# A change to a kernel

A Trainium2 kernel in raw Bass. Each change is traced through the code before it is run; then its result is given, and at the end why.

## The inputs

From the reference program:

~~~python
D_MODEL = 1024
BATCH = 1
SEQ = 512
DEPTH = 2
CHUNK = 64
Q_BLOCK = 128
EPS = 1e-6
MLA_HEADS = 6
MLA_Q_RANK = 256
MLA_KV_RANK = 128
MLA_NOPE = 64
MLA_ROPE = 32
MLA_V = 64
ROPE_THETA = 10000.0
DIFF_HEADS = 6
DIFF_QK = 32
DIFF_V = 2 * DIFF_QK
CH_HEADS = 4
CH_HD = 64
CH_LEFT = 8
CH_BAND = (CH_LEFT + 1) * CHUNK
REL_MAX = 256
N_REL = REL_MAX + CHUNK
MLA_WIDTH = MLA_HEADS * MLA_V
DIFF_WIDTH = DIFF_HEADS * DIFF_V
CH_WIDTH = CH_HEADS * CH_HD
MIX_WIDTH = MLA_WIDTH + DIFF_WIDTH + CH_WIDTH
IN_MLA = MLA_Q_RANK + MLA_KV_RANK + MLA_ROPE
IN_DIFF = 2 * DIFF_HEADS * 2 * DIFF_QK + DIFF_HEADS * DIFF_V
IN_CH = 3 * CH_WIDTH
IN_WIDTH = IN_MLA + IN_DIFF + IN_CH
D_FF = 2816
CONV_W = 3
DEPTH_2 = 1
N_HEADS_ATTN = 8
HEAD_DIM = 64
D_ATTN = N_HEADS_ATTN * HEAD_DIM
D_SSM = D_MODEL // 2
SSM_GROUP = 16
N_SSM_GROUPS = D_SSM // SSM_GROUP
SSM_STATE = 64
DT_MIN = 1e-3
DT_MAX = 1e-1
N_EXPERT_GROUPS = 4
EXPERTS_PER_GROUP = 8
TOP_K = 2
D_EXPERT = D_MODEL // 4
def setup_inputs(seed=0):
    out = dict(first_inputs(seed))
    for name, value in second_inputs(seed + 1).items():
        if name != "x":
            out[name + "_2"] = value
    return out
def setup_inputs(seed=0):
    import zlib
    import numpy as np
    out = dict(_drawn_inputs(seed))
    spreads = {}
    factors = {'mla_q_norm': 3.001,
     'mla_kv_norm': 2.957,
     'diff_norm': 3.172,
     'mla_out_norm': 2.887,
     'chunk_out_norm': 4.49,
     'norm_mix_g_2': 2.827,
     'q_norm_g_2': 7.855,
     'k_norm_g_2': 5.667,
     'ssm_A_re_2': 64.0,
     'ssm_B_im_2': 2.765,
     'ssm_C_re_2': 2.673,
     'b_router_group_2': 29.057,
     'b_router_expert_2': 8.0,
     'ssm_C_im_2': 2.835,
     'norm_ffn_g_2': 3.905}
    for name, (base, spread) in spreads.items():
        noise = np.random.default_rng([zlib.crc32(name.encode()), seed]).standard_normal(out[name].shape)
        drawn = base * np.exp(spread * noise) if base else spread * noise
        out[name] = __import__('jax').numpy.asarray(drawn.astype(out[name].dtype))
    for name, factor in factors.items():
        out[name] = (out[name] * factor).astype(out[name].dtype)
    return out
~~~

## The kernel

This version passes the check below. Parts that the changes do not touch are left out, as marked.

~~~python
import math
from contextlib import ExitStack
import concourse.bass as bass
from concourse import mybir
F32 = mybir.dt.float32
F32R = mybir.dt.float32r
I32 = mybir.dt.int32
ALU = mybir.AluOpType
ACT = mybir.ActivationFunctionType
AX_X = mybir.AxisListType.X
P = 128
T = 512
D = 1024
KD = D // P
NQ = T // P
LAYERS = 2
EPS = 1e-6
Q_RANK, KV_RANK, NOPE, ROPE, MLA_H, MLA_V = 256, 128, 64, 32, 6, 64
# ... lines 19 to 21 left out
JF = D_FF // P
MLA_SCALE = (NOPE + ROPE) ** -0.5
DIFF_SCALE = DIFF_QK ** -0.5
CH_SCALE = CH_HD ** -0.5
MASKED = -1e30
VCOLS = DIFF_H * DIFF_V + CH_H * CH_HD
SLOT = 2 * KD * P
RING = 3
FEATURE_BLOCKS = 7
TOKEN_BLOCKS = 3
BLOCKS_PROJ = FEATURE_BLOCKS + TOKEN_BLOCKS
BLOCKS_MLA = 2
BLOCKS_OUT = 4
BLOCKS_FFN_IN = JF
BLOCKS_FFN_OUT = 2 * KD
BLOCK_MLA = BLOCKS_PROJ
BLOCK_OUT = BLOCK_MLA + BLOCKS_MLA
BLOCK_FFN_IN = BLOCK_OUT + BLOCKS_OUT
BLOCK_FFN_OUT = BLOCK_FFN_IN + BLOCKS_FFN_IN
LAYER_BLOCKS = BLOCK_FFN_OUT + BLOCKS_FFN_OUT
assert LAYER_BLOCKS % RING == 0
BODY = 2 * RING
OUT_BUFFER = [n % 3 if n < BLOCKS_FFN_OUT - 2 else n % 2 for n in range(BLOCKS_FFN_OUT)]
ACTS_FIRST = 19
SPLIT_FFN = BLOCKS_PROJ + BLOCKS_OUT
SPLIT_OUT = SPLIT_FFN + JF
SPLITS = SPLIT_OUT + BLOCKS_FFN_OUT
H_HIGH_AT = 33
IN_WORK = H_HIGH_AT - JF - 6
# ... lines 51 to 61 left out
PAR_W = _at
# ... lines 63 to 100 left out
BETWEEN = {n - 1: ("token", n // NQ, n % NQ) for n in range(TOKEN_BLOCKS * NQ)}
BETWEEN.update({13 + 2 * n: name for n, name in enumerate(SMALL)})
assert 13 + 2 * SMALL.index(("uq", MLA_H - 1)) < FIRST_MLA - 4 and TOKEN_BLOCKS * NQ < 13
def attention_order():
    order = [BETWEEN[-1]]
    scored = 0
    for t in range(NPB + VALUE_LAG + NQ):
# ... lines 108 to 112 left out
        if 0 <= pair < PAIRS and kc < NQ:
            order.append(("heads", pair, kc))
        if LAG <= t < NPB + LAG:
            order.append(("turn", t - LAG))
# ... lines 117 to 137 stand in the diff
X_PARTS = 4
def squares_at(i, k, part=0):
    return SQUARES_AT[i] + ((2 * k + 1 - part) if i == FINAL else k) + 1
# ... lines 141 to 147 stand in the diff
    if n < BLOCK_MLA:
        return "token", n - FEATURE_BLOCKS, NQ - 1
    if n < BLOCK_OUT:
# ... lines 151 to 156 left out
def block_words(n):
    if n == FEATURE_BLOCKS + 2:
        return KD * P
    if n == BLOCK_MLA:
        return 2 * MLA_H * P
    if n == BLOCK_MLA + 1:
        return 2 * MLA_H * MLA_V
    if n >= BLOCK_FFN_OUT:
        return JF // 2 * P
    return SLOT
FH, FD = 8, 64
SSM = D // 2
SG, SC, SN = 32, 16, 64
# ... lines 170 to 221 left out
def attention2_order():
    order = []
# ... lines 224 to 280 left out
def fixed(p):
    return isinstance(p, int) and p < STEPS
# ... lines 283 to 290 stand in the diff
    with ExitStack() as ctx:
        def sb(name, shape, dt=F32):
            return ctx.enter_context(nc.sbuf_tensor(name, shape, dt))
        def sem(name):
            return ctx.enter_context(nc.semaphore(name))
        def second_names(*parts):
            with ExitStack() as place:
                return [place.enter_context(nc.sbuf_tensor(name, shape, dt)) for name, shape, dt in parts]
        x = sb("x", [P, KD, T])
        w_low, ring = [None] * RING, [None] * RING
# ... lines 301 to 304 left out
        par = sb("par", [P, PAR_W])
# ... lines 306 to 312 left out
        rstd = sb("rstd", [P, 2, T])
# ... lines 314 to 316 left out
        (h_low,) = second_names(("h_low", [P, KD, T], F32R))
        h = sb("h", [P, KD, T])
        (w_low[0],) = second_names(("w_low0", [P, SLOT], F32R))
        ring[0] = sb("ring0", [P, SLOT])
        (experts,) = second_names(("experts", [P, EXPERT_SLOTS * EXPERT_WORDS], F32))
        w_high = second_names(("before_w_high", [P, 6 * T], F32), *[(f"w_high{n}", [P, SLOT], F32R) for n in range(2)])[1:]
# ... lines 323 to 328 stand in the diff
        trig = extra[:, 4 * T:5 * T]
        pos_i = extra[:, 5 * T:6 * T].bitcast(I32)
        tmp = [extra[:, (2 + EXTRA_PROBS + n) * T:(3 + EXTRA_PROBS + n) * T] for n in range(4)]
        dist = extra[:, (6 + EXTRA_PROBS) * T:]
        h_high = second_names(("before_h_high", [P, H_HIGH_AT * T], F32), ("h_high", [P, KD, T], F32R))[1]
        h2_high, *mid_high, _, us_split, ys_split, mixed_both = second_names(
            ("h2_high", [P, KD, T], F32R), ("mid_high0", [P, SLOT], F32R), ("mid_high1", [P, SLOT], F32R), ("before_us", [P, 4 * T], F32),
            ("us_split", [P, SLOT], F32R), ("ys_split", [P, SLOT], F32R), ("mixed_both", [P, 2 * KD, T], F32R))
        act_low, _, act_high_first = second_names(
            ("act_low", [P, JF, T], F32R), ("between", [P, 6 * T], F32), ("act_high_first", [P, IN_WORK, T], F32R))
        tail = second_names(("before_tail", [P, 44 * T - 2 * NQ * P - 256], F32), ("tail", [P, 2 * NQ * P + 256], F32))[1]
        work = sb("work", [P, 22 * 1024])
        used = [0]
        def part(words):
            used[0] += words
            assert used[0] <= 22 * 1024
            return work[:, used[0] - words:used[0]]
# ... lines 346 to 377 left out
        act_high += [rstd_high[:]] + [h_high[:, n, :] for n in range(JF - EARLY)]
        sum_tiles = [work[:, (JF + 1 + n) * T:(JF + 2 + n) * T] for n in range(5)]
        table_tmp = [work[:, (41 + n) * T:(42 + n) * T] for n in range(3)]
# ... lines 381 to 386 stand in the diff
            if i == FFN2:
                return late_square[:, 0:T], (late_square[:, T:2 * T], rstd[:, 0, :])
            if part:
                return rstd[:, 0, :], (sum_tiles[3], sum_tiles[4])
# ... lines 391 to 453 left out
        bank = [ctx.enter_context(nc.psum_tensor(f"bank{b}", [P, T], F32)) for b in range(8)]
        def c(name, n=None):
            lo, hi = CON[name]
            return con[:, lo:hi] if n is None else con[:, lo + n:lo + n + 1]
# ... lines 458 to 460 left out
        def g(name, n):
            lo = PAR[name][0]
            return par[:, lo + n:lo + n + 1]
        pe_done = sem("pe_done")
# ... lines 465 to 474 left out
        par_in = sem("par_in")
# ... lines 476 to 479 left out
        squares = sem("squares")
# ... lines 481 to 486 stand in the diff
        mla_rstd = sem("mla_rstd")
# ... lines 488 to 510 left out
        h_split = sem("h_split")
        w_rounded = sem("w_rounded")
        w_split = sem("w_split")
# ... lines 514 to 519 left out
        ffn_act = sem("ffn_act")
# ... lines 521 to 597 left out
        def _(sp):
# ... lines 599 to 604 left out
            def load(l, n, src):
                if n >= RING:
                    sp.wait_ge(pe_done, done(l, *last_use(n - RING)))
                else:
                    sp.wait_ge(pe_done, done(l, *last_use(n - RING + LAYER_BLOCKS)) - PER_LAYER)
                sp.dma_start(ring[n % RING][:, 0:block_words(n)], src).then_inc(arrived[n % RING], 16)
            for l in range(LAYERS):
                if l:
                    sp.wait_ge(ffn_act, l * JF)
                sp.dma_start(par[:], a["par"][l]).then_inc(par_in, 16)
                for n in range(RING):
                    load(l, n, a["w_feature"][l * FEATURE_BLOCKS + n])
                if l == 0:
                    sp.dma_start(con2[:], a["con2"]).then_inc(con2_in, 16)
                if l:
# ... lines 620 to 638 left out
                with sp.Fori(1, JF // RING) as r:
                    for s in range(RING):
                        sp.wait_ge(pe_done, r * (2 * RING) + (done(l, "ffn_in", s, 1) - 2 * RING))
                        slot = (BLOCK_FFN_IN + s) % RING
                        sp.dma_start(ring[slot][:], a["w_ffn_in"][l * JF + r * RING + s]).then_inc(arrived[slot], 16)
                for n in range(JF // RING * RING, JF):
                    load(l, BLOCK_FFN_IN + n, a["w_ffn_in"][l * JF + n])
                for n in range(BLOCKS_FFN_OUT):
                    load(l, BLOCK_FFN_OUT + n, a["w_ffn_out"][l * BLOCKS_FFN_OUT + n])
            def load2(n, src):
                if n >= RING:
                    sp.wait_ge(pe_done, done2(*last_use2(n - RING)))
                else:
                    sp.wait_ge(pe_done, done(LAYERS - 1, *last_use(n - RING + LAYER_BLOCKS)))
                sp.dma_start(ring[n % RING][:], src).then_inc(arrived[n % RING], 16)
            load2(B2_U, a["w2_in"][0])
            sp.wait_ge(pe_done, done(LAYERS - 1, *last_use(B2_S - RING + LAYER_BLOCKS)))
# ... lines 656 to 734 left out
        def _(pe):
            order = []
            def finish(ins, *name):
                order.append(name)
                return ins.then_inc(pe_done, 1)
            def weights(l, n):
                pe.wait_ge(arrived[n % RING], l * (LAYER_BLOCKS // RING * 16) + 16 * (n // RING + 1))
                return ring[n % RING]
            def keep_busy(dst, count):
                for _ in range(count):
                    pe.matmul(dst[:], c("ones"), con[:, 0:T], start=True, stop=True)
            def norm_sum(i, dst, *name, part=0, idle=None):
                acc, pair = square_tiles(i, part)
                pe.wait_ge(summed, sums_at(i, KD - 2, part))
                pe.matmul(dst[:], c("ones"), acc, start=True, stop=False)
                if idle is not None:
                    keep_busy(idle, 1)
                pe.wait_ge(squares, squares_at(i, KD - 1, part))
                finish(pe.matmul(dst[:], c("ones"), pair[(KD - 1) % 2], start=False, stop=True), *name)
# ... lines 754 to 767 stand in the diff
                    pe.matmul(dst, high[:, at], h_low[:, k, :], start=False, stop=False)
                    return pe.matmul(dst, low[:, at], h_high[:, k, :], start=False, stop=p == KD - 1)
                def first_two(i, n0, slot, names, b0=0):
                    pe.wait_ge(w_split, l * SPLITS + (n0 + 1))
                    for p, k in enumerate(TILE_ORDER[i]):
                        pe.wait_ge(h_split, l * (3 * KD) + (i * KD + p + 1))
                        for s in range(2):
# ... lines 775 to 807 stand in the diff
                for k in range(2):
                    ins = pe.matmul(bank[4][:], c("ones"), sq3[:, k, :], start=k == 0, stop=k == 1)
                finish(ins, "sum_q", 0)
                pe.wait_ge(mla_squares, l * 3 + 3)
                pe.wait_ge(feature_out, l * 14 + 12)
                finish(pe.matmul(bank[3][:], c("ones"), sq3[:, 2, :], start=True, stop=True), "sum_kv", 0)
                def token_tile(b, tc):
# ... lines 815 to 818 left out
                    if tc == 0:
                        pe.wait_ge(w_split, l * SPLITS + (n + 1))
# ... lines 821 to 915 left out
                for b in range(1, BLOCKS_OUT):
                    pe.wait_ge(w_split, l * SPLITS + (BLOCKS_PROJ + b + 1))
                    for s in range(2):
                        m = 2 * b + s
                        pe.wait_ge(x_added, l * (2 * KD) + (m - 1))
                        for k in range(KD):
# ... lines 922 to 929 stand in the diff
                    for s in range(2):
# ... lines 931 to 946 stand in the diff
                for j in range(BODY, JF // BODY * BODY):
                    order.extend([("ffn_in", j, 0), ("ffn_in", j, 1)])
                for j in range(JF // BODY * BODY, JF):
                    ffn_in((BLOCK_FFN_IN + j) % RING, j, j, l * (2 * JF) + (2 * j - 3))
                def ffn_out(m, lo, hi):
                    n = 2 * m + lo // (JF // 2)
                    high, low = w_high[OUT_BUFFER[n]], w_low[(BLOCK_FFN_OUT + n) % RING]
                    dst = bank[4 + m % 2][:]
                    pe.wait_ge(w_split, l * SPLITS + (SPLIT_OUT + n + 1))
# ... lines 956 to 971 left out
                for m in range(2, KD):
# ... lines 973 to 979 stand in the diff
            keep_busy(bank[2], 1)
# ... lines 981 to 987 left out
            pe.wait_ge(w_split, U_SPLIT)
            for k in range(KD):
                pe.wait_ge(h_split, H2_SPLITS + k + 1)
# ... lines 991 to 994 left out
            def mid_tile(i):
                name, n = MID_TILES[i][0], B2_MID + i // 2
                high, low = mid_high[i // 2 % 2], w_low[n % RING]
# ... lines 998 to 1292 left out
        def _(pool):
# ... lines 1294 to 1425 left out
        def _(act):
            def root(i):
                act.activation(rstd[:, 0, :], bank[7][:], ACT.Ln, scale=1.0 / D, bias=c("eps")).then_inc(logs, 1)
                act.wait_ge(logs, i + 1)
                act.activation(rstd[:, 1, :], rstd[:, 0, :], ACT.Exp, scale=-0.5).then_inc(rstd_ready, 1)
            def square(i, k, part=0):
# ... lines 1432 to 1434 left out
                act.activation(pair[k % 2] if k else acc, x[:, k, :], ACT.Square, scale=joint_gains[:, k:k + 1] if part else 1.0)\
                   .then_inc(squares, 1)
            act.preload_act_table_set("natural_log_exp_and_others")
# ... lines 1438 to 1455 stand in the diff
                if l == 0:
                    act.wait_ge(con2_in, 16)
                    act.activation(s5[:, 15, :], c2("log_dt"), ACT.Exp).then_inc(s5_act, 1)
                for t in range(14):
                    if l == 0 and t == 3:
# ... lines 1461 to 1464 left out
                        act.wait_ge(trig_angle, 12)
# ... lines 1466 to 1471 stand in the diff
                        act.wait_ge(roped, l * (MLA_H + 2) + 1)
                        act.activation(stat[:, 0, 0:1], c("eps"), ACT.Copy).then_inc(feature_out, 1)
                        act.wait_ge(feature_out, l * 14 + 3)
                        for k in range(3):
                            act.activation(sq3[:, k, :], cqkv[:, k, :], ACT.Square).then_inc(mla_squares, 1)
                    else:
                        scale = 1.0 if 7 <= t < 10 or t >= 12 else (c("diff_q", t - 4) if t < 7 else CH_SCALE)
                        dst = {4: 0, 5: 1, 6: 2, 7: 3, 8: 4, 9: 5, 10: 6, 11: 7, 12: 8, 13: 9}[t]
                        act.activation(qk[:, dst, :], bank[t % 4][:], ACT.Copy, scale=scale).then_inc(feature_out, 1)
                    if t % 2 and t < 13:
                        round_weights((t + 3) // 2, (t + 3) // 2 % 2)
                def mla_roots():
                    act.wait_ge(pe_done, done(l, "sum_q", 0))
                    act.activation(tmp[2][:], bank[4][:], ACT.Ln, scale=1.0 / Q_RANK, bias=c("eps")).then_inc(mla_logs, 1)
                    act.wait_ge(pe_done, done(l, "sum_kv", 0))
                    act.activation(tmp[3][:], bank[3][:], ACT.Ln, scale=1.0 / KV_RANK, bias=c("eps")).then_inc(mla_logs, 1)
# ... lines 1488 to 1510 left out
                for u, (kind, hd, m, i) in enumerate(MAPS):
# ... lines 1512 to 1514 left out
                    act.activation(probs[u % PBUF][:, 0:nk], probs[u % PBUF][:, 0:nk], ACT.Exp, bias=stat[:, 0, u:u + 1],
                                   scale=-1.0, accum_out=rsum[:, u:u + 1]).then_inc(exped, 1)
# ... lines 1517 to 1536 left out
                for n, k in enumerate(TILE_OF_PAIR):
# ... lines 1538 to 1540 left out
                    act.activation(osq[:, k, :], h[:, k, :], ACT.Square).then_inc(out_squares, 1)
                for n, (lo, hi) in enumerate(OUT_NORM_TILES):
                    act.wait_ge(pe_done, done(l, "out_norm", n))
                    width = 64 if hi == lo + 1 else (hi - lo) * P
                    act.activation(orst[n][:], bank[n][:], ACT.Ln, scale=1.0 / width, bias=c("eps")).then_inc(out_logs, 1)
                for n in range(5):
                    act.wait_ge(out_logs, l * 5 + (n + 1))
                    act.activation(orst[n][:], orst[n][:], ACT.Exp, scale=-0.5).then_inc(out_rstd, 1)
                for p, k in enumerate(TILE_ORDER[1]):
                    act.wait_ge(out_normed, l * KD + (p + 1))
                    act.activation(h_high[:, k, :], h[:, k, :], ACT.Copy).then_inc(h_rounded, 1)
                    if p == 1:
                        round_weights(BLOCK_OUT + 1, 1)
# ... lines 1554 to 1568 stand in the diff
                                       scale=conv_g(2, s, j), bias=conv_g(3, s, j)).then_inc(conv_base, 1)
                def silu(par_, ready):
                    act.wait_ge(conv_done, ready)
                    act.activation(sil[par_], conv[2 * par_ + 1], ACT.Silu).then_inc(silued, 1)
                def conv_g(tap, s, j):
                    lo = PAR["conv_w"][0] + tap * 2 * JF + s * JF
# ... lines 1575 to 1582 stand in the diff
                    for n in range(lo, hi):
                        act.wait_ge(ffn_act, l * JF + (n + 1))
                        act.activation(act_high[n], act_ff[:, n, :], ACT.Copy).then_inc(act_rounded, 1)
# ... lines 1586 to 1606 left out
                if l + 1 == LAYERS:
# ... lines 1608 to 1610 left out
                    act.activation(joint_gains, joint_gains, ACT.Exp, scale=0.5).then_inc(s5_act, 1)
                    act.wait_ge(s5_act, 5)
                for m in range(KD):
# ... lines 1614 to 1619 left out
                        act.wait_ge(pe_done, done(l, "ffn_out", m))
                        round_out(2 * m + 3)
# ... lines 1622 to 1633 stand in the diff
            act.activation(wf_split[:, 0, :], c2("w_f"), ACT.Copy).then_inc(w_rounded, 1)
            act.wait_ge(arrived[B2_S % RING], RING0 + 16 * (B2_S // RING + 1))
            act.activation(bmat.rearrange("p a c n -> p (a c n)"), ring[B2_S % RING][:, 0:2 * ST * SPC], ACT.Copy).then_inc(b_copied, 1)
            act.wait_ge(pe_done, done2("norm2", 0))
            act.activation(sum_tiles[3], bank[6][:], ACT.Ln, scale=1.0 / D, bias=eps_squared).then_inc(final_log, 1)
            act.wait_ge(final_log, 1)
            act.activation(rstd[:, 0, :], sum_tiles[3], ACT.Exp, scale=-0.5).then_inc(final_act, 1)
            act.wait_ge(pe_done, done2("norm2", 1))
            act.activation(sum_tiles[1], bank[7][:], ACT.Ln, scale=1.0 / D, bias=c("eps")).then_inc(final_log, 1)
            act.wait_ge(final_log, 2)
            act.activation(rstd[:, 1, :], sum_tiles[1], ACT.Exp, scale=-0.5).then_inc(final_act, 1)
            def mid_weights(b):
# ... lines 1646 to 1649 left out
                act.activation(mid_high[b % 2][:], ring[n % RING][:], ACT.Copy).then_inc(w_rounded, 1)
# ... lines 1651 to 1741 left out
            for u in range(FH * NQ):
                nk = (u % NQ + 1) * P
                act.wait_ge(maxed2, u + 1)
                act.activation(probs2[:, u % PBUF2, 0:nk], probs2[:, u % PBUF2, 0:nk], ACT.Exp, bias=stat[:, 0, u:u + 1],
                               scale=-1.0, accum_out=rsum[:, u:u + 1]).then_inc(exped2, 1)
# ... lines 1747 to 1811 left out
        def _(dve):
# ... lines 1813 to 1877 left out
            def s5_factors():
# ... lines 1879 to 1898 left out
                assert made[0] == S5_STEPS
            for l in range(LAYERS):
                def lower(slot, par_, words, count, lo=0):
                    dve.wait_ge(w_rounded, count)
# ... lines 1903 to 1929 stand in the diff
                   .then_inc(lam_step, 1)
                dve.wait_ge(lam_step, l * 5 + 1)
                dve.reduce_sum(lam[:, 0:2], lamp[:].rearrange("p (a d) -> p a d", a=2), AX_X).then_inc(lam_step, 1)
                lower_proj(2)
                dve.wait_ge(lam_exp, l + 1)
                dve.tensor_tensor(lam[:, 4:5], lam[:, 3:4], lam[:, 2:3], ALU.subtract).then_inc(lam_step, 1)
                dve.wait_ge(lam_step, l * 5 + 3)
                dve.tensor_tensor(lam[:, 5:6], lam[:, 4:5], g("lam_init", 0), ALU.subtract).then_inc(lam_step, 1)
                lo = PAR["diff_norm"][0]
                dve.tensor_scalar(gdiff[:], par[:, lo:lo + 3], g("one_minus_lam_init", 0), None, ALU.mult).then_inc(lam_step, 1)
# ... lines 1940 to 1964 left out
                def normalise_cqkv():
                    for k in range(3):
                        dve.wait_ge(mla_rstd, l * 2 + (1 if k < 2 else 2))
                        gain = g("q_norm", k) if k < 2 else g("kv_norm", 0)
# ... lines 1969 to 2049 left out
                    inverted += 1
                for n in range((NPB - 1 - HEAD_EVAC) // PAIR + 1, PAIRS):
# ... lines 2052 to 2059 stand in the diff
                    for k in range(lo, hi):
                        p = TILE_OF_PAIR.index(k)
                        gain = g("mla_out", k) if k < 3 else (gdiff[:, k - 3:k - 2] if k < 6 else g("chunk_out", k - 6))
                        dve.scalar_tensor_tensor(h[:, k, :], h[:, k, :], gain, orst[n][:], ALU.mult, ALU.mult)\
# ... lines 2064 to 2069 left out
                for m in range(KD):
# ... lines 2071 to 2073 left out
                    dve.tensor_tensor(x[:, m, :], x[:, m, :], bank[5 + m % 2][:], ALU.add).then_inc(x_added, 1)
                    if m in (1, 3):
# ... lines 2076 to 2085 stand in the diff
                def conv_rest(j, jj):
                    par_ = jj % 2
# ... lines 2088 to 2130 left out
                for m in range(KD):
# ... lines 2132 to 2143 left out
                    if m >= 2:
                        if l + 1 < LAYERS:
                            add_square(l * 2 + 2, m - 1)
# ... lines 2147 to 2152 stand in the diff
                dve.wait_ge(w_rounded, at)
                dve.tensor_tensor(w_low[n % RING][:], ring[n % RING][:], high[:], ALU.subtract).then_inc(w_split, 1)
            def split_mid(b):
                lower_block(B2_MID + b, mid_high[b % 2], MID_SPLIT + b)
            def lower_tile2(at, src, high, low):
                dve.wait_ge(h_rounded, at)
                dve.tensor_tensor(low, src, high, ALU.subtract).then_inc(h_split, 1)
            dve.wait_ge(w_rounded, F_SPLIT)
            dve.tensor_tensor(wf_split[:, 1, :], c2("w_f"), wf_split[:, 0, :], ALU.subtract).then_inc(w_split, 1)
# ... lines 2162 to 2257 left out
            def normalise_qk(t, s_):
                dst = qa if t < 4 else ka
                gain = s5[:, 16, 0:1] if t < 4 else c2("k_gain")
# ... lines 2261 to 2533 left out
def layout(inputs):
# ... lines 2535 to 2543 left out
    L = LAYERS
# ... lines 2545 to 2571 left out
    par = np.zeros((L, P, PAR_W), f)
# ... lines 2573 to 2594 left out
    feature = np.r_[0:kr, kr - 64:kr + ROPE, swapped, df:df + 2 * dqk, ch:ch + 2 * cw]
# ... lines 2596 to 2643 left out
    at, takes = np.array(QUAD_AT + [LISTS - 1])[quad], np.array(SINGLES + [0])[quad]
# ... lines 2645 to 2650 left out
    order = np.r_[ucol:ucol + SSM, 0:fcol]
# ... lines 2652 to 2656 left out
    for gi in range(SG):
        st, half_ = divmod(gi, 2)
        ch0, n0 = gi % 8 * SC, half_ * SN
# ... lines 2660 to 2689 left out
~~~

## The check

Each version is built for the chip and then run in the instruction-level simulator with its race detector on. The run must end, and the outputs must be finite and agree with the reference within bounds. A version can fail by a data race, a semaphore race, a deadlock, NaN or inf, wrong values, a read of memory that it has not written, or a refusal by the build. The simulator fills memory that was never written with NaN and refuses most reads of bytes that still belong to an earlier tile.

## Change 1, to the kernel above

~~~diff
--- before.py
+++ after.py
@@ -117,21 +117,22 @@
         if t in BETWEEN:
             order.append(BETWEEN[t])
     return order
-def layer_outputs():
-    out = [("norm", 0), ("plain", 0)]
+def layer_outputs(l):
+    raw = [[("raw", norm, k) for k in range(KD - 1)] for norm in range(2)]
+    out = [("norm", 0)] + raw[0] if l == 0 else raw[0][:2] + [("norm", 0)] + raw[0][2:]
     out += [("feature", t) for t in range(2 * FEATURE_BLOCKS)]
     out += [("sum_q", 0), ("sum_kv", 0)]
     out += attention_order()
     out += [("out_norm", n) for n in range(5)]
     out += [("w_out", m) for m in range(KD)]
-    out += [("norm", 1), ("plain", 1)]
+    out += raw[1][:2] + [("norm", 1)] + raw[1][2:]
     out += [("ffn_in", j, s) for j in range(JF) for s in range(2)]
     out += [("ffn_half", 0), ("ffn_half", 1), ("ffn_out", 0), ("ffn_out", 1)]
     out += [(name, m) for m in range(2, KD) for name in ("ffn_half", "ffn_out")]
     return out
-LAYER_OUT = layer_outputs()
-PER_LAYER = len(LAYER_OUT)
-PLACE = {name: n + 1 for n, name in enumerate(LAYER_OUT)}
+LAYER_OUT = [layer_outputs(l) for l in range(LAYERS)]
+PER_LAYER = len(LAYER_OUT[0])
+PLACE = [{name: n + 1 for n, name in enumerate(names)} for names in LAYER_OUT]
 SQUARES_AT = (0, KD, 2 * KD, 3 * KD, 4 * KD, 6 * KD)
 SUMS_AT = (0, 0, KD - 2, 2 * (KD - 2), 3 * (KD - 2), 5 * (KD - 2))
 FINAL, FFN2 = 2 * LAYERS, 2 * LAYERS + 1
@@ -141,7 +142,7 @@
 def sums_at(i, k, part=0):
     return SUMS_AT[i] + ((2 * (k - 1) + 1 - part) if i == FINAL else k - 1) + 1
 def done(l, *name):
-    return l * PER_LAYER + (PER_LAYER + PLACE[name])
+    return l * PER_LAYER + (PER_LAYER + PLACE[l][name])
 def last_use(n):
     if n < FEATURE_BLOCKS:
         return "feature", 2 * n + 1
@@ -283,8 +284,7 @@
 def pass_set(p):
     return p % 2 if fixed(p) else 0
 OUT_NORM_TILES = [(3, 4), (4, 5), (5, 6), (6, 8), (0, 3)]
-PLAIN = 2
-SPLIT_ORDER = tuple(range(PLAIN, KD)) + tuple(range(PLAIN))
+SPLIT_ORDER = tuple(range(2, KD)) + tuple(range(2))
 TILE_ORDER = (SPLIT_ORDER, TILE_OF_PAIR, SPLIT_ORDER)
 assert TILE_OF_PAIR == tuple(k for lo, hi in OUT_NORM_TILES for k in range(lo, hi))
 def build(nc, a, out):
@@ -323,6 +323,7 @@
         spare_high, _, tmp_high = second_names(("spare_high", [P, CH_H, T], F32R), ("between_highs", [P, 10 * T], F32),
                                              ("tmp_high", [P, 2, T], F32R))
         w2_first = second_names(*[(f"w2_first{n}", [P, SLOT], F32R) for n in range(2)])
+        raw_low = second_names(("before_raw_low", [P, 6 * T], F32), ("raw_low", [P, KD, T], F32R))[1]
         extra = sb("extra", [P, (4 + 1 + 1 + EXTRA_PROBS) * T + P * NQ * (NQ + 1) // 2])
         spare = extra[:, 0:CH_H * T].rearrange("p (h t) -> p h t", h=CH_H)
         rel = extra[:, 6 * T:(6 + CH_H) * T].rearrange("p (h t) -> p h t", h=CH_H)
@@ -381,6 +382,11 @@
         both_gains = s5[:, 17, 0:KD]
         joint_gains = s5[:, 18, 0:KD]
         eps_squared = s5[:, 19, 0:1]
+        def raw_high(l, norm, k):
+            if norm or l == 0:
+                return act_low[:, k, :]
+            return h_low[:, k + 4, :] if k < 4 else (h_high[:, k + 2, :] if k < 6 else h_low[:, k - 6, :])
+        first_squares = work[:, KD * T:2 * KD * T].rearrange("p (k t) -> p k t", k=KD)
         late_square = work[:, 28 * T - 5 * T // 2:28 * T - T // 2]
         assert (EARLY_EXPERTS * EXPERT_WORDS + KD * 2 * DE) - (4 + 1 + 1 + EXTRA_PROBS) * T - P * NQ * (NQ + 1) // 2 == 28 * T - 5 * T // 2
         def square_tiles(i, part=0):
@@ -481,6 +487,9 @@
         logs = sem("logs")
         rstd_ready = sem("rstd_ready")
         normed = sem("normed")
+        raw_made = sem("raw_made")
+        raw_split = sem("raw_split")
+        raw_scaled = sem("raw_scaled")
         feature_out = sem("feature_out")
         mla_squares = sem("mla_squares")
         mla_logs = sem("mla_logs")
@@ -754,14 +763,12 @@
             pe.sem_inc(pe_done, PER_LAYER)
             pe.wait_ge(con_in, 16)
             for l in range(LAYERS):
-                if l:
-                    norm_sum(l * 2, bank[7], "norm", 0, idle=bank[6])
-                else:
+                if l == 0:
                     for k in range(KD):
                         pe.wait_ge(squares, squares_at(0, k))
-                        ins = pe.matmul(bank[7][:], c("ones"), h[:, k, :], start=k == 0, stop=k == KD - 1)
+                        ins = pe.matmul(bank[7][:], c("ones"), first_squares[:, k, :], start=k == 0, stop=k == KD - 1)
                     finish(ins, "norm", 0)
-                keep_busy(bank[6], 2 if l else 3)
+                    keep_busy(bank[6], 2)
                 def three(dst, high, low, at, k, p=None):
                     p = k if p is None else p
                     pe.matmul(dst, high[:, at], h_high[:, k, :], start=p == 0, stop=False)
@@ -775,33 +782,38 @@
                             ins = three(bank[b0 + s][:], w_high[0], w_low[slot], slice((k * 2 + s) * P, (k * 2 + s + 1) * P), k, p)
                             if p == KD - 1:
                                 finish(ins, *names[s])
-                def first_two_plain(norm, i, n, n0, names):
-                    w = weights(l, n)
-                    for k in range(PLAIN):
-                        pe.wait_ge(normed, l * (2 * KD) + (norm * KD + k + 1))
+                def raw_block(norm, n, n0, names):
+                    pe.wait_ge(w_split, l * SPLITS + (n0 + 1))
+                    for k in range(KD):
+                        if k == 2 and (l or norm):
+                            norm_sum(l * 2 + norm, bank[7], "norm", norm)
+                        pe.wait_ge(raw_split, (l * 2 + norm) * KD + (k + 1))
+                        high = raw_high(l, norm, k)
                         for s in range(2):
-                            ins = pe.matmul(bank[s][:], w[:, (k * 2 + s) * P:(k * 2 + s + 1) * P], h[:, k, :], start=k == 0, stop=False)
-                    finish(ins, "plain", norm)
-                    pe.wait_ge(w_split, l * SPLITS + (n0 + 1))
-                    for k in range(PLAIN, KD):
-                        pe.wait_ge(h_split, l * (3 * KD) + (i * KD + k - PLAIN + 1))
-                        for s in range(2):
-                            ins = three(bank[s][:], w_high[0], w_low[n % RING], slice((k * 2 + s) * P, (k * 2 + s + 1) * P), k, k)
+                            at = slice((k * 2 + s) * P, (k * 2 + s + 1) * P)
+                            pe.matmul(bank[s][:], w_high[0][:, at], high, start=k == 0, stop=False)
+                            pe.matmul(bank[s][:], w_high[0][:, at], raw_low[:, k, :], start=False, stop=False)
+                            ins = pe.matmul(bank[s][:], w_low[n % RING][:, at], high, start=False, stop=k == KD - 1)
                             if k == KD - 1:
                                 finish(ins, *names[s])
-                def wait_plain(i, p):
-                    if p >= KD - PLAIN:
+                        if k < KD - 1:
+                            finish(ins, "raw", norm, k)
+                def second_block(i, n, n0, names):
+                    pe.wait_ge(w_split, l * SPLITS + (n0 + 1))
+                    for p, k in enumerate(SPLIT_ORDER):
                         pe.wait_ge(h_split, l * (3 * KD) + (i * KD + p + 1))
-                first_two_plain(0, 0, 0, 0, [("feature", 0), ("feature", 1)])
-                for n in range(1, FEATURE_BLOCKS):
+                        for s in range(2):
+                            ins = three(bank[2 + s][:], w_high[1], w_low[n % RING], slice((k * 2 + s) * P, (k * 2 + s + 1) * P), k, p)
+                            if p == KD - 1:
+                                finish(ins, *names[s])
+                raw_block(0, 0, 0, [("feature", 0), ("feature", 1)])
+                second_block(0, 1, 1, [("feature", 2), ("feature", 3)])
+                for n in range(2, FEATURE_BLOCKS):
                     pe.wait_ge(w_split, l * SPLITS + (n + 1))
                     for s in range(2):
                         t = 2 * n + s
-                        if t >= 4:
-                            pe.wait_ge(feature_out, l * 14 + (t - 3))
+                        pe.wait_ge(feature_out, l * 14 + (t - 3))
                         for p, k in enumerate(SPLIT_ORDER):
-                            if t == 2:
-                                wait_plain(0, p)
                             ins = three(bank[t % 4][:], w_high[n % 2], w_low[n % RING], slice((k * 2 + s) * P, (k * 2 + s + 1) * P), k, p)
                         finish(ins, "feature", t)
                 pe.wait_ge(mla_squares, l * 3 + 2)
@@ -922,8 +934,6 @@
                             ins = three(bank[5 + m % 2][:], w_high[b % 2], w_low[(BLOCK_OUT + b) % RING],
                                         slice((k * 2 + s) * P, (k * 2 + s + 1) * P), k)
                         finish(ins, "w_out", m)
-                norm_sum(l * 2 + 1, bank[7], "norm", 1, idle=bank[4])
-                keep_busy(bank[4], 2)
                 def ffn_in(slot, j, jj, used_up):
                     par_ = jj % 2
                     pe.wait_ge(w_split, j + (l * SPLITS + (SPLIT_FFN + 1)))
@@ -931,16 +941,15 @@
                         if used_up is not None:
                             pe.wait_ge(conv_done, used_up + s)
                         for p, k in enumerate(SPLIT_ORDER):
-                            if isinstance(j, int) and j == 1 and s == 0:
-                                wait_plain(2, p)
                             ins = three(bank[2 * par_ + s][:], w_high[par_], w_low[slot], slice((k * 2 + s) * P, (k * 2 + s + 1) * P), k, p)
                         if isinstance(j, int):
                             finish(ins, "ffn_in", j, s)
                         else:
                             ins.then_inc(pe_done, 1)
-                first_two_plain(1, 2, BLOCK_FFN_IN, SPLIT_FFN, [("ffn_in", 0, 0), ("ffn_in", 0, 1)])
-                for j in range(1, BODY):
-                    ffn_in((BLOCK_FFN_IN + j) % RING, j, j, l * (2 * JF) + (2 * j - 3) if j >= 2 else None)
+                raw_block(1, BLOCK_FFN_IN, SPLIT_FFN, [("ffn_in", 0, 0), ("ffn_in", 0, 1)])
+                second_block(2, BLOCK_FFN_IN + 1, SPLIT_FFN + 1, [("ffn_in", 1, 0), ("ffn_in", 1, 1)])
+                for j in range(2, BODY):
+                    ffn_in((BLOCK_FFN_IN + j) % RING, j, j, l * (2 * JF) + (2 * j - 3))
                 with pe.Fori(1, JF // BODY) as r:
                     for s in range(BODY):
                         ffn_in((BLOCK_FFN_IN + s) % RING, r * BODY + s, s, r * (2 * BODY) + (l * (2 * JF) + (2 * s - 3)))
@@ -973,7 +982,7 @@
                     pe.wait_ge(x_added, l * (2 * KD) + (KD + m - 1))
                     ffn_out(m, 0, JF // 2)
                     ffn_out(m, JF // 2, JF)
-            assert order == LAYERS * LAYER_OUT
+            assert order == sum(LAYER_OUT, [])
             del order[:]
             norm_sum(FINAL, bank[6], "norm2", 0, part=1, idle=bank[2])
             norm_sum(FINAL, bank[7], "norm2", 1)
@@ -1438,18 +1447,33 @@
             act.wait_ge(con_in, 16)
             for k in range(KD):
                 act.wait_ge(x_in[k * X_PARTS // KD], 16)
-                act.activation(h[:, k, :], x[:, k, :], ACT.Square).then_inc(squares, 1)
+                act.activation(first_squares[:, k, :], x[:, k, :], ACT.Square).then_inc(squares, 1)
+            act.wait_ge(par_in, 16)
+            def round_raw(l, norm, k):
+                act.activation(raw_high(l, norm, k), x[:, k, :], ACT.Copy, scale=g("ffn_norm" if norm else "attn_norm", k))\
+                   .then_inc(raw_made, 1)
             for l in range(LAYERS):
                 def round_weights(n, par_, words=SLOT, lo=0, at=l):
                     act.wait_ge(arrived[n % RING], at * (LAYER_BLOCKS // RING * 16) + 16 * (n // RING + 1))
                     act.activation(w_high[par_][:, lo:words], ring[n % RING][:, lo:words], ACT.Copy).then_inc(w_rounded, 1)
                 if l == 0:
-                    round_weights(0, 0, lo=PLAIN * 2 * P)
-                round_weights(1, 1)
+                    round_raw(0, 0, 0)
+                    round_raw(0, 0, 1)
+                    round_weights(0, 0)
+                    for k in range(2, 5):
+                        round_raw(0, 0, k)
+                else:
+                    round_weights(1, 1)
                 act.wait_ge(pe_done, done(l, "norm", 0))
                 root(l * 2)
-                for k in TILE_ORDER[0]:
-                    act.wait_ge(normed, l * (2 * KD) + (k + 1))
+                if l == 0:
+                    for k in range(5, KD):
+                        round_raw(0, 0, k)
+                    round_weights(1, 1)
+                for p, k in enumerate(SPLIT_ORDER):
+                    if l and k == 6:
+                        act.wait_ge(pe_done, done(l, "raw", 0, 5))
+                    act.wait_ge(normed, l * (2 * KD) + (p + 1))
                     act.activation(h_high[:, k, :], h[:, k, :], ACT.Copy).then_inc(h_rounded, 1)
                 act.wait_ge(lam_step, l * 5 + 2)
                 act.activation(lam[:, 2:4], lam[:, 0:2], ACT.Exp).then_inc(lam_exp, 1)
@@ -1466,6 +1490,8 @@
                         act.activation(trig[:], table_tmp[0][:], ACT.Sin).then_inc(trig_sin, 1)
                         act.preload_act_table_set("natural_log_exp_and_others")
                     act.wait_ge(pe_done, done(l, "feature", t))
+                    if t < 2:
+                        act.wait_ge(raw_scaled, l * 4 + (t + 1))
                     if t < 3:
                         act.activation(cqkv[:, t, :], bank[t % 4][:], ACT.Copy).then_inc(feature_out, 1)
                     elif t == 3:
@@ -1554,15 +1580,18 @@
                 for m in range(KD):
                     if m in (1, 3, 5):
                         act.wait_ge(pe_done, done(l, "w_out", m))
-                        round_weights(BLOCK_OUT + m // 2 + 2, m // 2 % 2, lo=PLAIN * 2 * P if m == 5 else 0)
+                        round_weights(BLOCK_OUT + m // 2 + 2, m // 2 % 2)
                     act.wait_ge(x_added, l * (2 * KD) + (m + 1))
                     square(l * 2 + 1, m)
+                    round_raw(l, 1, m)
                 round_weights(BLOCK_FFN_IN + 1, 1)
                 act.wait_ge(pe_done, done(l, "norm", 1))
                 root(l * 2 + 1)
                 def conv_tap(j, par_, ready, free):
                     for s in range(2):
                         act.wait_ge(pe_done, ready + s)
+                        if j == 0:
+                            act.wait_ge(raw_scaled, l * 4 + (s + 3))
                         if free is not None:
                             act.wait_ge(ffn_act, free)
                         act.activation(conv[2 * par_ + s], bank[2 * par_ + s][:], ACT.Identity,
@@ -1575,8 +1604,8 @@
                     if isinstance(j, int):
                         return par[:, lo + j:lo + j + 1]
                     return par[:, bass.ds(j + lo, 1)]
-                for p, k in enumerate(TILE_ORDER[2]):
-                    act.wait_ge(normed, l * (2 * KD) + (KD + k + 1))
+                for p, k in enumerate(SPLIT_ORDER):
+                    act.wait_ge(normed, l * (2 * KD) + (KD + p + 1))
                     act.activation(h_high[:, k, :], h[:, k, :], ACT.Copy).then_inc(h_rounded, 1)
                 words = block_words(BLOCK_FFN_OUT)
                 def round_acts(lo, hi):
@@ -1622,12 +1651,15 @@
                     else:
                         act.wait_ge(pe_done, done(l, "ffn_half", m))
                         if l + 1 < LAYERS:
-                            round_weights(0, 0, lo=PLAIN * 2 * P, at=l + 1)
+                            round_weights(0, 0, at=l + 1)
                         else:
                             round_weights(B2_U, 0, at=LAYERS)
                     act.wait_ge(x_added, l * (2 * KD) + (KD + m + 1))
                     if l + 1 < LAYERS:
                         square(l * 2 + 2, m)
+                        if m == 0:
+                            act.wait_ge(par_in, l * 16 + 32)
+                        round_raw(l + 1, 0, m)
                     else:
                         square(FINAL, m, part=1)
                         square(FINAL, m)
@@ -1903,27 +1935,41 @@
                     dve.tensor_tensor(w_low[slot][:, lo:words], ring[slot][:, lo:words], w_high[par_][:, lo:words],
                                       ALU.subtract).then_inc(w_split, 1)
                 def lower_proj(n, l=l):
-                    lower(n % RING, n % 2, block_words(n), l * SPLITS + (n + 1), PLAIN * 2 * P if n == 0 and l < LAYERS else 0)
+                    lower(n % RING, n % 2, block_words(n), l * SPLITS + (n + 1))
                 def lower_tile(i, p):
                     k = TILE_ORDER[i][p]
                     dve.wait_ge(h_rounded, l * (3 * KD) + (i * KD + p + 1))
                     dve.tensor_tensor(h_low[:, k, :], h[:, k, :], h_high[:, k, :], ALU.subtract).then_inc(h_split, 1)
-                def normalise_and_split(norm, i, gain):
+                def normalise_and_split(norm, i, gain, names):
                     dve.wait_ge(rstd_ready, l * 2 + (norm + 1))
-                    for k in range(KD + 2):
-                        if k < KD:
+                    for n in range(KD + 2):
+                        if n < KD:
+                            k = SPLIT_ORDER[n]
+                            if l and norm == 0 and k in (4, 0):
+                                dve.wait_ge(pe_done, done(l, "raw", 0, 3) if k else done(l, "feature", 1))
                             dve.scalar_tensor_tensor(h[:, k, :], x[:, k, :], gain(k), rstd[:, 1, :], ALU.mult, ALU.mult)\
                                .then_inc(normed, 1)
-                        if k > PLAIN + 1:
-                            lower_tile(i, k - 2 - PLAIN)
-                    dve.wait_ge(pe_done, done(l, "plain", norm))
-                    for p in range(KD - PLAIN, KD):
-                        lower_tile(i, p)
+                        if n > 1:
+                            lower_tile(i, n - 2)
+                        if l == 0 and norm == 0 and n == 3:
+                            lower_proj(1)
+                    for s in range(2):
+                        dve.wait_ge(pe_done, done(l, *names[s]))
+                        dve.tensor_tensor(bank[s][:], bank[s][:], rstd[:, 1, :], ALU.mult).then_inc(raw_scaled, 1)
+                def lower_raw(l, norm, k):
+                    dve.wait_ge(raw_made, (l * 2 + norm) * KD + (k + 1))
+                    dve.scalar_tensor_tensor(raw_low[:, k, :], x[:, k, :], g("ffn_norm" if norm else "attn_norm", k), raw_high(l, norm, k),
+                                             ALU.mult, ALU.subtract).then_inc(raw_split, 1)
                 if l == 0:
+                    dve.wait_ge(par_in, 16)
+                    lower_raw(0, 0, 0)
+                    lower_raw(0, 0, 1)
                     lower_proj(0)
-                lower_proj(1)
-                dve.wait_ge(par_in, l * 16 + 16)
-                normalise_and_split(0, 0, lambda k: g("attn_norm", k))
+                    for k in range(2, KD):
+                        lower_raw(0, 0, k)
+                else:
+                    lower_proj(1)
+                normalise_and_split(0, 0, lambda k: g("attn_norm", k), [("feature", 0), ("feature", 1)])
                 lo = PAR["lam"][0]
                 lam4 = par[:, lo:lo + 4 * DIFF_QK].rearrange("p (a b d) -> p a b d", a=2, b=2)
                 dve.tensor_tensor(lamp[:].rearrange("p (a d) -> p a d", a=2), lam4[:, :, 0, :], lam4[:, :, 1, :], ALU.mult)\
@@ -2052,8 +2098,7 @@
                     head_evac(n)
                 def lower_in(j, jj):
                     n = BLOCK_FFN_IN + jj
-                    lower(n % RING, jj % 2, SLOT, j + (l * SPLITS + (SPLIT_FFN + 1)),
-                          PLAIN * 2 * P if isinstance(j, int) and j == 0 else 0)
+                    lower(n % RING, jj % 2, SLOT, j + (l * SPLITS + (SPLIT_FFN + 1)))
                 lower_w_out(0)
                 for n, (lo, hi) in enumerate(OUT_NORM_TILES):
                     dve.wait_ge(out_rstd, l * 5 + (n + 1))
@@ -2076,10 +2121,13 @@
                         lower_w_out(m // 2 + 2)
                     if m >= 2:
                         add_square(l * 2 + 1, m - 1)
+                    if m:
+                        lower_raw(l, 1, m - 1)
                     if m == 5:
                         lower_in(0, 0)
+                lower_raw(l, 1, KD - 1)
                 lower_in(1, 1)
-                normalise_and_split(1, 2, lambda k: g("ffn_norm", k))
+                normalise_and_split(1, 2, lambda k: g("ffn_norm", k), [("ffn_in", 0, 0), ("ffn_in", 0, 1)])
                 def conv_g(tap, s, j):
                     lo = PAR["conv_w"][0] + tap * 2 * JF + s * JF
                     return par[:, lo + j:lo + j + 1] if isinstance(j, int) else par[:, bass.ds(j + lo, 1)]
@@ -2147,6 +2195,12 @@
                         else:
                             add_square(FINAL, m - 1, part=1)
                             add_square(FINAL, m - 1)
+                    if l + 1 < LAYERS and m:
+                        if m == 1:
+                            dve.wait_ge(par_in, l * 16 + 32)
+                        lower_raw(l + 1, 0, m - 1)
+                if l + 1 < LAYERS:
+                    lower_raw(l + 1, 0, KD - 1)
                 dve.wait_ge(x_added, l * (2 * KD) + 2 * KD)
                 dve.memset(lam[:, 7:8], 0.0).then_inc(layer_end, 1)
             def lower_block(n, high, at):
~~~

### Trace

1. Hunks in the diff's order.
 - `layer_outputs(l)`, `LAYER_OUT`, `PLACE`, `done`: "plain" goes and seven "raw" names per norm arrive. "norm" 0 stands first in layer 0 and after raw 0 and 1 in layer 1. The names alter `pe_done` counts.
 - `SPLIT_ORDER`: same value, `PLAIN` dropped.
 - `raw_low`: 8T words as F32R, 6T into `extra`.
 - `raw_high`, `first_squares`: tiles in `act_low`, `h_low`, `h_high` and work 8T to 16T.
 - Three semaphores: `raw_made`, `raw_split`, `raw_scaled`.
 - PE: `first_squares` feeds bank 7; `raw_block` fills banks 0 and 1; `second_block` fills banks 2 and 3; `norm_sum` moves inside `raw_block`.
 - ACT: `round_raw` at start, in w_out and in ffn_out; full-width `round_weights`; `raw_scaled` waits; a `par_in` wait in ffn_out.
 - DVE: `lower_raw`, a new `normalise_and_split` order, scaling of banks 0 and 1, and `par_in` waits at start and in ffn_out.
 - SP has no hunk.

2. `pe_done` counts. Each norm loses "plain" and gains 7 names, so both layers have equal length. In layer 0, `finish` gives norm 0, then raw 0..6, then feature 0 and 1. In layer 1, `raw_block` finishes raw 0 and 1, then `norm_sum` finishes "norm", then raw 2..6. Norm 1 takes the second order in both layers because `if k == 2 and (l or norm)` is true. At k = 7 only the two named outputs finish. This agrees with the lists.

3. Start of layer 0. ACT squares eight tiles, waits `par_in` 16, makes raw 0 and 1, rounds block 0, then makes raw 2..4. It waits for norm 0 and then makes raw 5..7. PE's norm 0 needs only `squares`. DVE waits `par_in` 16, lowers raw 0 and 1, then block 0, then raw 2..7, counts 1..8. `raw_made` 6..8 arrive after `root(0)`, which depends on neither DVE nor the raw block. No cycle forms. SP's first action in the loop is the layer 0 `par` DMA, with no `ffn_act` wait at l = 0, so 16 arrives.

4. Does block 1 meet a cycle in layer 0? DVE calls `lower_proj(1)` at n = 3, and ACT rounds it after `root` and raw 7, before its normed loop. DVE's n = 2 and 3 steps call `lower_tile` 0 and 1, which wait `h_rounded` 1 and 2, which need normed 1 and 2, already issued at n = 0 and 1. Closed by `round_weights(1, 1)` standing ahead of ACT's loop.

5. Layer 1 borrowed tiles. Raw 0..3 sit in h_low 4..7, raw 4 and 5 in h_high 6 and 7, raw 6 and 7 in h_low 0 and 1. DVE writes h in order 2,3,4,5,6,7,0,1. Before 4 it waits `done(l, "raw", 0, 3)`; before 0 it waits `("feature", 1)`. ACT waits raw 5 before h_high 6. The `h_low` allocation has the same start as `h`, so these are the right fences.

6. Banks 0 and 1. DVE multiplies after `done(l, *names[s])`, with one PSUM tensor and one SBUF tensor, 4-byte output. ACT reads after `raw_scaled` l*4+1, +2 for features and +3, +4 for ffn_in block 0. Layer 1 gives 5..8. PE's bank 0 reuse at t = 4 waits `feature_out` l*14+1, which follows the scaled read. Values are consistent. The placement of `conv` and `cqkv` against the raw tiles is in omitted lines, so nothing is concluded there.

7. w_out phase, norm 1. ACT at m adds `square` then `round_raw(l, 1, m)`. DVE at m = 1 lowers raw 0, at m = 5 raw 4, and raw 7 after the loop. ACT's `round_weights` at m = 5 comes at the head of its iteration, before the `x_added` wait, so `lower_in(0, 0)` receives its count. The layer's own `par` is already loaded in this phase.

8. ffn_out phase of layer 0, preparing layer 1. ACT at m = 0 runs `act.wait_ge(par_in, l * 16 + 32)`, that is 32. Who brings `par_in` to 32 and when? The printed increments are `sp.dma_start(par[:], a["par"][l]).then_inc(par_in, 16)` at the head of SP's layer loop: 16 at l = 0 and 32 at l = 1. The removed DVE wait, `l * 16 + 16`, asked for 32 only in layer 1, which agrees with two loads.

9. Where is SP when ACT asks? The layer 1 `par` DMA follows, on the same SP stream, the whole of layer 0's `for n in range(BLOCKS_FFN_OUT): load(l, BLOCK_FFN_OUT + n, ...)`, with 16 blocks. `load` waits `done(l, *last_use(n - RING))`, RING = 3. So block 3 waits for block 0's use, block 8 for block 5's, and block 15 for block 12's. With `n = 2 * m + lo // (JF // 2)`, block 12 is m = 6, first half. The body of `last_use` for these blocks is left out, but a slot cannot be reloaded before its earlier block is consumed. The layer 1 `par` load therefore needs PE to have passed the first half of ffn_out 6.

10. Can PE reach block 12 with ACT stopped at m = 0? `ffn_out` waits `w_split` at SPLIT_OUT + n + 1. The split comes from DVE's lower, which waits for ACT's `w_rounded`. ACT's printed call is `round_out(2 * m + 3)`: block 11 at m = 4, block 13 at m = 5. Some roundings are in omitted lines, but `OUT_BUFFER` gives only three high buffers (n % 3, later n % 2), and the ring has three slots. Block 12 cannot be rounded before earlier blocks are consumed, and the pattern puts it around m = 4 or 5. ACT never leaves m = 0.

11. Run by hand. PE finishes ffn_out 0, DVE adds x, ACT squares tile 0 and waits at 32. `par_in` stands at 16. PE can use the few blocks already rounded, about up to block 3, then stops on `w_split`. SP fills up to three slots ahead and stops on `pe_done`, short of block 15. DVE stops too: in its m = 1 iteration it has its own `par_in` 32 wait. The cycle is ACT → SP's par DMA → PE block 12 → ACT's rounding.

12. Could an omitted SP stretch load `par` earlier? That would add increments beyond the two that the former wait counted, and no SP line changes. The wait `sp.wait_ge(ffn_act, l * JF)` before the second load is met by then (22 acts), so it is not the blocker; stream order is.

13. The riskiest memory question, `raw_low` over `extra` 6T to 14T where `rel` also lies, depends on omitted DMA lines and stays open. The finding in steps 8 to 11 holds on every schedule, because each edge is a semaphore wait or in-order issue on one engine. The forecast is a deadlock in layer 0's ffn_out, at ACT's m = 0 wait for `par_in` 32.

Verdict before the run: it deadlocks (chance of passing: 4 in 100).

### Result

The version failed with a data race.

~~~text
RaceCondition: Single-core race (core 0)
WRITE(w_high0) without proper synchronization with prior op WRITE(raw_low) which is DVE instruction #14, but this WRITE is only synchronized with DVE instructions through #0.
Prior Instruction I-14135 : DVE TensorScalarPtr wait:S[raw_made]>=1 out=[dt.float32r@raw_low_set:[[4096, 128], [1, 512]]] in=[dt.float32@x_set:[[4096, 128], [1, 512]], dt.float32@par_set:[[333, 128], [1, 1]], dt.float32r@act_low_set:[[11264, 128], [1, 512]]] op0=AluOpType.mult reverse0=False op1=AluOpType.subtract reverse1=False apply_transpose=False is_tensor_scalar_addr=False is_scalar_tensor_tensor=True is_tensor_tensor_scan=False negate_second_output=False  update:S[raw_split]++1
Current Instruction I-11731 : ACT Activation wait:S[arrived0]>=16 out=[dt.float32r@w_high0_set:[[2048, 128], [1, 2048]]] in=[dt.float32@ring0_set:[[2048, 128], [1, 2048]], 0, 1, 0] func=ActivationFunctionType.Copy  update:S[w_rounded]++1
~~~

## Trying a fix

`round_weights(0, 0)` writes `w_high0` while DVE's raw tile 0 (`raw_made` >= 1), instruction #14, is ordered with ACT only through #0. `w_high` and `raw_low` are both placed 6T after the start of `extra`; two slots of 4T fill 6T to 14T, exactly `raw_low`. The raw block needs both live, so a wait cannot cure the `raw_low` line. Tiles 8 to 15 of `act_low` are free once the squares return to `h`. In layer 0's ffn_out they hold activations, so DVE must lower layer 1's tiles after the last `ffn_out`. Evacuations likely reuse `work`, so scaling waits for both outputs. Steps 8 to 11 hold too: layer 1's `par` must load early, after three ffn_out blocks and 22 `ffn_act`.

~~~diff
--- before.py
+++ after.py
@@ -324,5 +324,4 @@
                                              ("tmp_high", [P, 2, T], F32R))
         w2_first = second_names(*[(f"w2_first{n}", [P, SLOT], F32R) for n in range(2)])
-        raw_low = second_names(("before_raw_low", [P, 6 * T], F32), ("raw_low", [P, KD, T], F32R))[1]
         extra = sb("extra", [P, (4 + 1 + 1 + EXTRA_PROBS) * T + P * NQ * (NQ + 1) // 2])
         spare = extra[:, 0:CH_H * T].rearrange("p (h t) -> p h t", h=CH_H)
@@ -387,5 +386,6 @@
                 return act_low[:, k, :]
             return h_low[:, k + 4, :] if k < 4 else (h_high[:, k + 2, :] if k < 6 else h_low[:, k - 6, :])
-        first_squares = work[:, KD * T:2 * KD * T].rearrange("p (k t) -> p k t", k=KD)
+        first_squares = h
+        raw_low = act_low[:, KD:2 * KD, :]
         late_square = work[:, 28 * T - 5 * T // 2:28 * T - T // 2]
         assert (EARLY_EXPERTS * EXPERT_WORDS + KD * 2 * DE) - (4 + 1 + 1 + EXTRA_PROBS) * T - P * NQ * (NQ + 1) // 2 == 28 * T - 5 * T // 2
@@ -619,7 +619,6 @@
                 sp.dma_start(ring[n % RING][:, 0:block_words(n)], src).then_inc(arrived[n % RING], 16)
             for l in range(LAYERS):
-                if l:
-                    sp.wait_ge(ffn_act, l * JF)
-                sp.dma_start(par[:], a["par"][l]).then_inc(par_in, 16)
+                if l == 0:
+                    sp.dma_start(par[:], a["par"][0]).then_inc(par_in, 16)
                 for n in range(RING):
                     load(l, n, a["w_feature"][l * FEATURE_BLOCKS + n])
@@ -654,4 +653,7 @@
                     load(l, BLOCK_FFN_IN + n, a["w_ffn_in"][l * JF + n])
                 for n in range(BLOCKS_FFN_OUT):
+                    if n == RING and l + 1 < LAYERS:
+                        sp.wait_ge(ffn_act, (l + 1) * JF)
+                        sp.dma_start(par[:], a["par"][l + 1]).then_inc(par_in, 16)
                     load(l, BLOCK_FFN_OUT + n, a["w_ffn_out"][l * BLOCKS_FFN_OUT + n])
             def load2(n, src):
@@ -1955,5 +1957,5 @@
                             lower_proj(1)
                     for s in range(2):
-                        dve.wait_ge(pe_done, done(l, *names[s]))
+                        dve.wait_ge(pe_done, done(l, *names[1]))
                         dve.tensor_tensor(bank[s][:], bank[s][:], rstd[:, 1, :], ALU.mult).then_inc(raw_scaled, 1)
                 def lower_raw(l, norm, k):
@@ -2196,10 +2198,9 @@
                             add_square(FINAL, m - 1, part=1)
                             add_square(FINAL, m - 1)
-                    if l + 1 < LAYERS and m:
-                        if m == 1:
-                            dve.wait_ge(par_in, l * 16 + 32)
-                        lower_raw(l + 1, 0, m - 1)
                 if l + 1 < LAYERS:
-                    lower_raw(l + 1, 0, KD - 1)
+                    dve.wait_ge(pe_done, done(l, "ffn_out", KD - 1))
+                    dve.wait_ge(par_in, l * 16 + 32)
+                    for k in range(KD):
+                        lower_raw(l + 1, 0, k)
                 dve.wait_ge(x_added, l * (2 * KD) + 2 * KD)
                 dve.memset(lam[:, 7:8], 0.0).then_inc(layer_end, 1)
~~~

`raw_low` no longer shares bytes with `w_high`, and `h` holds the first squares as it did before the change. The early `par` load breaks the cycle: ACT needs block 3 only after all 22 activations exist. The `par_in` total stays 32. The main risk is a left-out early write into tiles 8 to 15 of `work`, or a left-out reader of `par` after `ffn_act`. Slightly better than even. Chance of passing: 56 in 100.

The patched version failed with a data race.

~~~text
RaceCondition: Single-core race (core 0)
WRITE(work) without proper synchronization with prior op READ(act_low) which is PE instruction #2768, but this WRITE is only synchronized with PE instructions through #2763.
Prior Instruction I-3895 :  PE Matmult out=[dt.float32@bank1_set:[[512, 128], [1, 512]]] in=[dt.float32r@act_low_set+4096:[[11264, 128], [1, 512]], dt.float32r@w_high0_set+128:[[2048, 128], [1, 128]]] start_tensor_calc=False stop_tensor_calc=False tile_size=(128, 128) tile_position=(0, 0) 
Current Instruction I-10949 :  PL Memset wait:S[layer_end]>=2 out=[dt.float32@work_set+2162688:[[22528, 32], [1, 6144]]] mode=Const constant=0  update:S[padded]++1
~~~

### A second try, on top of the first

The run shows the first fault gone; the first patch's new place for `raw_low` brought this one. Pool's memset writes `work` partitions 96 to 127, words 0 to 6143, 0 to 12T. PE #2768 reads `act_low` at word 4096, 8T: `raw_low` tile 0 in layer 1's `raw_block`. Pool's wait, `layer_end` >= 2, covers PE only through #2763, because DVE raises `layer_end` without waiting for that block. DVE must raise it after layer 1's scaling, which waits for ("feature", 1). SP's left-out waits likely stand after three ring loads, so none feeds that block. In layer 0 the left-out memset may precede the raw tiles; they overwrite these rows, so DVE zeroes them once PE has read the tiles.

~~~diff
--- before.py
+++ after.py
@@ -1958,4 +1958,6 @@
                     for s in range(2):
                         dve.wait_ge(pe_done, done(l, *names[1]))
+                        if l == 0 and norm == 0 and s == 0:
+                            dve.memset(work[96:P, 0:12 * T], 0.0)
                         dve.tensor_tensor(bank[s][:], bank[s][:], rstd[:, 1, :], ALU.mult).then_inc(raw_scaled, 1)
                 def lower_raw(l, norm, k):
@@ -1973,4 +1975,6 @@
                     lower_proj(1)
                 normalise_and_split(0, 0, lambda k: g("attn_norm", k), [("feature", 0), ("feature", 1)])
+                if l:
+                    dve.memset(lam[:, 7:8], 0.0).then_inc(layer_end, 1)
                 lo = PAR["lam"][0]
                 lam4 = par[:, lo:lo + 4 * DIFF_QK].rearrange("p (a b d) -> p a b d", a=2, b=2)
@@ -2204,5 +2208,6 @@
                         lower_raw(l + 1, 0, k)
                 dve.wait_ge(x_added, l * (2 * KD) + 2 * KD)
-                dve.memset(lam[:, 7:8], 0.0).then_inc(layer_end, 1)
+                if l + 1 == LAYERS:
+                    dve.memset(lam[:, 7:8], 0.0).then_inc(layer_end, 1)
             def lower_block(n, high, at):
                 dve.wait_ge(w_rounded, at)
~~~

The `layer_end` total is unchanged, and the increment for layer 1 now follows PE's last raw read, so Pool's memset is ordered after it. Layer 0's extra memset touches only rows that raw tiles have just filled. A left-out waiter for `layer_end` that layer 1's first blocks need would deadlock, and left-out Pool lines could race with the new memset. About even. Chance of passing: 54 in 100.

The patched version passed the check.

The run confirms the new place of `raw_low`, the early `par` load and the later `layer_end` together, on no chip. This cures the fault and keeps the raw block. It gives up lowering layer 1's tiles during ffn_out and holds back the waiters for the `layer_end` count that the end of layer 0 used to raise. "DVE must raise it" is too strong: tiles clear of 0 to 12T would need no such wait for this memset. The first try's "Tiles 8 to 15 of `act_low` are free" is false of tiles 8 to 11 in layer 1, which Pool's memset writes. The zeroing memset, the fence for evacuations and the reading of SP's waits guess at left-out lines. The `layer_end` count rests on one too: the printed lines raise it once a layer, so a count of 2 that does not wait for layer 1's raw block needs a left-out increment, which #2763 in the message implies.

## Why change 1 failed

Names that an overlay helper gives to the same bytes may not be live together; the code's layout shows it, and the Trainium skill, on its page "Trainium Architecture — The Big Picture", calls unsynchronised concurrent access to the same memory a real hazard. Sharing alone is no fault: before the change other names, `rel` among them, already shared bytes with `w_high`, and that version passed.

A chip is harmed whatever the timing: `lower_raw(0, 0, 2)` and `lower_raw(0, 0, 3)` overwrite `w_high0` after `lower_proj(0)`.

For the second race, a release signal has to follow the last reader of the bytes released.

The trace in hindsight. Step 13 went wrong: "The riskiest memory question, `raw_low` over `extra` 6T to 14T where `rel` also lies, depends on omitted DMA lines and stays open." It compared the new name only with views of `extra`, although the printed `w_high` line has the same skip and the same base. Step 3 followed `round_weights(0, 0)` and the `lower_raw` calls by counts alone and never compared their bytes. Step 7 did the same in the w_out phase, where the raw tiles again fall on `w_high`.

The `par_in` cycle of steps 8 to 11 survives a recount: block 15's load needs block 12's use, while ACT stops at m = 0 and DVE at m = 1. No run showed it, since the race comes at the start of layer 0 and the first try mended both. Step 13 forecast that deadlock although the race is met earlier. In the patched version SP loads the next `par` before ffn_out block 3, ACT still waits at m = 0, and DVE waits after its ffn_out loop.

To carry over. When a change adds a name through an overlay helper that allocates and frees, add up its byte range against every other name that can reach those bytes, whether an overlay from the same or another base, a plain tensor or a view of one, and ask which of them are live together. Do the same for the place to which a repair moves it, and check which signal releases those bytes.
